# A change to a kernel

A Trainium2 kernel in Tile. Each change is traced through the code before it is run; then its result is given, and at the end why.

## The inputs

From the reference program:

~~~python
D_MODEL = 2048
BATCH = 1
SEQ = 256
DEPTH = 1
CTX_LEN = 256
GRID_W = 64
D_CONV = D_MODEL // 2
CONV_WIDTH = 31
CONV_PAD = (CONV_WIDTH - 1) // 2
D_HGRN = D_MODEL // 2
HGRN_HEAD_DIM = 128
HGRN_HEADS = D_HGRN // HGRN_HEAD_DIM
HGRN_CHUNK = 64
D_FF = 4 * D_MODEL
N_MOD = 6
EPS = 1e-6
D_IN = 5 * D_HGRN + 2 * D_CONV + 2 * D_MODEL
kernel_name = 'hybrid_conformer_hgrn2_diffusion_block'
_drawn_inputs = setup_inputs
def setup_inputs(seed: int = 0) -> dict:
    key = jax.random.key(seed)
    ks = jax.random.split(key, 24)
    f32 = jnp.float32
    def nrm(k, shape, scale):
        return jax.random.normal(k, shape, f32) * scale
    def gain(k, shape):
        return 1.0 + 0.05 * jax.random.normal(k, shape, f32)
    return {
        'x': nrm(ks[0], (BATCH, SEQ, D_MODEL), 1.0),
        'c': nrm(ks[1], (BATCH, D_MODEL), 1.0),
        'ctx': nrm(ks[2], (BATCH, CTX_LEN, D_MODEL), 1.0),
        'c_ctx': nrm(ks[3], (D_MODEL,), 1.0),
        'w_mod': nrm(ks[4], (DEPTH, D_MODEL, N_MOD * D_MODEL), 0.5 * D_MODEL ** -0.5),
        'b_mod': nrm(ks[5], (DEPTH, N_MOD * D_MODEL), 0.02),
        'norm_pre_mix': gain(ks[6], (DEPTH, D_MODEL)),
        'norm_post_mix': gain(ks[7], (DEPTH, D_MODEL)),
        'norm_pre_mlp': gain(ks[8], (DEPTH, D_MODEL)),
        'norm_post_mlp': gain(ks[9], (DEPTH, D_MODEL)),
        'w_in': nrm(ks[10], (DEPTH, D_MODEL, D_IN), D_MODEL ** -0.5),
        'conv_dw_w': nrm(ks[11], (DEPTH, CONV_WIDTH, D_CONV), CONV_WIDTH ** -0.5),
        'conv_dw_b': nrm(ks[12], (DEPTH, D_CONV), 0.02),
        'conv_ln_g': gain(ks[13], (DEPTH, D_CONV)),
        'conv_ln_b': nrm(ks[14], (DEPTH, D_CONV), 0.02),
        'conv_pw_w': nrm(ks[15], (DEPTH, D_CONV, D_MODEL), D_CONV ** -0.5),
        'hgrn_lb_logits': nrm(ks[16], (2, DEPTH + 1, D_HGRN), 0.5),
        'hgrn_norm_g': gain(ks[17], (DEPTH, D_HGRN)),
        'hgrn_out_w': nrm(ks[18], (DEPTH, D_HGRN, D_MODEL), D_HGRN ** -0.5),
        'w_out': nrm(ks[19], (DEPTH, D_MODEL, D_MODEL), D_MODEL ** -0.5),
        'mlp_w1': nrm(ks[20], (DEPTH, D_MODEL, D_FF), D_MODEL ** -0.5),
        'mlp_w2': nrm(ks[21], (DEPTH, D_FF, D_MODEL), D_FF ** -0.5),
    }
def setup_inputs(seed=0):
    import zlib
    import numpy as np
    out = dict(_drawn_inputs(seed))
    spreads = {}
    factors = {'ctx': 5.557,
     'c_ctx': 6.981,
     'norm_pre_mix': 3.022,
     'norm_post_mix': 3.584,
     'norm_pre_mlp': 3.554,
     'norm_post_mlp': 3.82,
     'conv_dw_b': 20.792,
     'conv_ln_g': 23.655,
     'conv_ln_b': 61.48,
     'hgrn_lb_logits': 6.371,
     'hgrn_norm_g': 5.442}
    for name, (base, spread) in spreads.items():
        noise = np.random.default_rng([zlib.crc32(name.encode()), seed]).standard_normal(out[name].shape)
        drawn = base * np.exp(spread * noise) if base else spread * noise
        out[name] = __import__('jax').numpy.asarray(drawn.astype(out[name].dtype))
    for name, factor in factors.items():
        out[name] = (out[name] * factor).astype(out[name].dtype)
    return out
~~~

## The kernel

This version passes the check below. Parts that the changes do not touch are left out, as marked.

~~~python
import collections
from contextlib import ExitStack
import numpy as np
import concourse.bass as bass
import concourse.tile as tile
from concourse import mybir
F32 = mybir.dt.float32
F32R = mybir.dt.float32r
I32 = mybir.dt.int32
U8 = mybir.dt.uint8
AF = mybir.ActivationFunctionType
ALU = mybir.AluOpType
P = 128
T = 256
D = 2048
KT = D // P
DH = 1024
NH = 8
CW = 31
PAD = 15
GW = 64
ROWS = T // GW
EPS = 1e-6
TW = 1024
PAGE = 1024
NPAGE = 30
AHEAD = 4
LAST = 3
FIRST = 3
END = 6
WARM = 28
PB = 4
LIVE = 3
RAWS = 5
KP = 12
WHOLE = 2
FETCH = 13
_PACK = [("c", 16), ("cc", 16), ("bmod", 96), ("g_pm", 16), ("g_pl", 16),
         ("dww", 8 * CW), ("dwb", 8), ("lng", 8), ("lnb", 8), ("lbl", 32), ("hng", 8), ("ident", 128)]
_OFF = {}
_o = 0
for _n, _w in _PACK:
    _OFF[_n] = (_o, _w)
    _o += _w
NPACK = _o
LEVELS = (1, 2, 4, 8, 16, 32)
class Stream:
    def __init__(self, kn):
        self.kn = kn
        self.items = []
        self.done = 0
        self.behind = []
        self.ready = collections.deque()
        self.raws = collections.deque()
        self.dma = None
    def add(self, ap, paged=False):
        self.items.append((ap, None, paged))
    def add_whole(self, ap, paged=False):
        self.items.append((ap, "whole", paged))
    def add_gemv(self, ap, fn):
        self.items.append((ap, fn, False))
    def fetch(self):
        ap, fn, paged = self.items[self.done + len(self.raws)]
        kn = self.kn
        if fn == "whole" and paged:
            raw = kn.page(F32, "rawpage")[:, :TW]
        else:
            raw = kn.wp.tile([P, TW], F32, name="raw", tag="raw", bufs=RAWS)
        with ExitStack() as after:
            if kn.queued is not None and self.dma is not None:
                after.enter_context(kn.tc.issue_after(self.dma.ins))
            self.dma = kn.nc.sync.dma_start(raw, ap)
        self.raws.append(raw)
    def fetch_to(self, n):
        while len(self.raws) < n:
            out = [fn == "whole" and paged for _, fn, paged in self.items[self.done:self.done + len(self.raws) + 1]]
            if out.count(False) > RAWS or out.count(True) > FETCH - RAWS:
                return
            self.fetch()
    def whole(self):
        self.fetch_to(1)
        self.done += 1
        return self.raws.popleft()
    def prepare(self, behind=()):
        self.fetch_to(1)
        ap, fn, paged = self.items[self.done]
# ... lines 87 to 96 left out
        else:
            hi = kn.wp.tile([P, TW], F32R, name="whi", tag="whi", bufs=AHEAD)
            lo = kn.wp.tile([P, TW], F32R, name="wlo", tag="wlo", bufs=AHEAD)
# ... lines 100 to 107 left out
        self.ready.append((hi, lo))
    def next(self, ahead=AHEAD):
        while len(self.ready) < ahead and self.done < len(self.items):
            self.prepare()
        while ahead > 1 and self.done < len(self.items) and self.items[self.done][1] is not None:
            self.prepare()
        return self.ready.popleft()
class Kernel:
    def __init__(self, ctx, tc, a, out):
# ... lines 117 to 120 left out
        self.wp = ctx.enter_context(tc.tile_pool(name="wp", bufs=1))
        self.pg = ctx.enter_context(tc.tile_pool(name="pg", bufs=1))
        self.sp = ctx.enter_context(tc.tile_pool(name="sp", bufs=1))
        self.cp = ctx.enter_context(tc.tile_pool(name="cp", bufs=1))
        self.dr = ctx.enter_context(tc.tile_pool(name="dr", bufs=1, space=bass.MemoryType.DRAM))
        self.ps = ctx.enter_context(tc.tile_pool(name="ps", bufs=1, space=bass.MemoryType.PSUM))
# ... lines 127 to 129 left out
        self.queued = None
    def push(self, gen):
        self.bg.append(gen)
        return gen
    def pump(self, us):
        self.credit = max(self.credit, min(self.credit + us, 2.5))
        for gen in list(self.bg)[:LIVE]:
            while self.credit > 0:
                try:
                    with self.tc.issue_after(self.los[-2].ins):
                        cost = next(gen)
                except StopIteration:
                    self.bg.remove(gen)
                    break
                if cost is None:
                    break
                self.credit -= abs(cost)
                if cost < 0:
                    break
    def finish(self, gen):
        while gen in self.bg:
            self.credit = 100.0
            self.pump(0.0)
        self.credit = 0.0
    def pe(self, fn, *args, **kw):
        with ExitStack() as after:
            if self.queued:
                after.enter_context(self.tc.issue_after(self.queued[-1]))
            ins = fn(*args, **kw)
        if self.queued is not None:
            self.queued.append(ins.ins)
        return ins
    def page(self, dt, name):
        return self.pg.tile([P, PAGE], dt, name=name, tag="page", bufs=NPAGE)
    def bank(self):
        return self.ps.tile([P, 512], F32, name="bank", tag="bank", bufs=8)
    def small(self, n, name):
        if n <= T:
            return self.sp.tile([P, T], F32, name=name, tag="t1", bufs=7)[:, :n]
        if n <= 512:
            return self.sp.tile([P, 512], F32, name=name, tag="t2", bufs=5)[:, :n]
        return self.page(F32, name)[:, :n]
    def at(self, pages, b, n=1):
        return pages[b // PB][:, (b % PB) * T:(b % PB + n) * T]
    def pages(self, n, dt, name):
        return [self.page(dt, f"{name}{j}") for j in range(n)]
    def parts(self, n, name):
        pages = [self.page(F32R, f"{name}{j}") for j in range(n // 2)]
        return [pages[b // 2][:, (b % 2) * 512:(b % 2 + 1) * 512] for b in range(n)]
    def operand(self, parts):
        return lambda k: (parts[k][:, :T], parts[k][:, T:], parts[k])
    def split_parts(self, src, parts, b, n):
        for j in range(n):
            self.split(src[:, j * T:(j + 1) * T], parts[b + j][:, :T], parts[b + j][:, T:])
    def total(self, acc, out):
        t = self.small(T, "terms")
        self.nc.scalar.copy(out=t, in_=acc[:, T:])
        self.nc.vector.tensor_tensor(out, acc[:, :T], t, op=ALU.add)
    def totals(self, accs, out):
        for j, acc in enumerate(accs):
            self.total(acc, out[:, j * T:(j + 1) * T])
        return out
    def split(self, src, hi, lo):
        return self.nc.scalar.activation(out=hi, in_=src, func=AF.Copy), self.nc.vector.tensor_tensor(lo, src, hi.bitcast(F32), op=ALU.subtract)
    def mm3(self, out, w, x, first, last):
        mm = self.nc.tensor.matmul
        self.pe(mm, out, w[0], x[0], start=first, stop=False)
        self.pe(mm, out, w[0], x[1], start=False, stop=False)
        self.pe(mm, out, w[1], x[0], start=False, stop=last)
    def mm2(self, bank, w, x, ks, nk):
        nc = self.nc
        cut = lambda i: slice(i * P, (i + 1) * P)
        for i, k in enumerate(ks):
            nc.tensor.matmul(bank, w[0][:, cut(i)], x(k)[2], start=(k == 0), stop=False)
        for i, k in enumerate(ks):
            nc.tensor.matmul(bank[:, T:], w[1][:, cut(i)], x(k)[0], start=False, stop=(k == nk - 1))
    def mm3r(self, out, x, w, first, last):
        mm = self.nc.tensor.matmul
        self.pe(mm, out, x[0], w[0], start=first, stop=False)
        self.pe(mm, out, x[0], w[1], start=False, stop=False)
        self.pe(mm, out, x[1], w[0], start=False, stop=last)
    def blocks(self, n, x, nk, evac, us, group=2, first=0):
        for b0 in range(first, first + n, group):
            accs = []
            for j in range(group):
                accs.append(self.bank())
                for h in range(nk // 8):
                    hi, lo = self.stream.next()
                    self.mm2(accs[j], (hi, lo), x, range(8 * h, 8 * h + 8), nk)
                    if h < nk // 8 - 1 or j < group - 1:
                        self.pump(us)
            evac(b0, accs)
            self.pump(us)
    def tokens(self, x, evac, us, end=False, nk=KT, groups=2, pairs=False, pre=None, halves=False, begin=None, turnwise=False):
        order = [(tb, j) for j in range(2) for tb in range(2)] if pairs else [(tb, j) for tb in range(2) for j in range(2)]
        def banks(g):
            accs = [self.bank() for _ in range(4)]
            def part(w, k, tb, j):
                xh, xl = x(k)[:2]
                t, c = slice(tb * P, (tb + 1) * P), slice(j * 512, (j + 1) * 512)
                self.mm3r(accs[2 * tb + j], (xh[:, t], xl[:, t]), (w[0][:, c], w[1][:, c]), k == 0, k == (nk - END if end and g == groups - 1 and halves and (tb, j) == order[-1] else nk) - 1)
            return accs, part
        ahead = nk // 2 if turnwise else 0
        begun = []
        for g in range(groups if ahead else 0):
            begun.append(banks(g))
            for k in range(ahead):
                if pre is not None:
                    pre(g, k)
                w = self.stream.next(AHEAD)
                for tb, j in order:
                    begun[g][1](w, k, tb, j)
                self.pump(us)
        for g in range(groups):
            last = end and g == groups - 1
            n = nk - (END if last else LAST)
            accs, part = begun[g] if ahead else banks(g)
            for k in range(ahead, n):
                if pre is not None:
                    pre(g, k)
                w = self.stream.next(AHEAD)
                for tb, j in order:
                    part(w, k, tb, j)
                self.pump(us)
            ws = [self.stream.next(min(AHEAD, nk - k) if last else AHEAD) for k in range(n, nk)]
            if last and begin is not None:
                next(begin)
                for tb, j in order[:3]:
                    for k, w in enumerate(ws):
                        part(w, n + k, tb, j)
                for tb, j in order[:3]:
                    evac(tb, 2 * g + j, accs[2 * tb + j])
                self.queued = []
                for k, w in enumerate(ws):
                    if k == END - 1:
                        next(begin)
                    part(w, n + k, 1, 1)
                next(begin)
# ... lines 268 to 287 left out
            self.pump(us)
    def cut(self, pages, tb, c):
        return pages[2 * tb + c // 2][:, (c % 2) * 512:(c % 2 + 1) * 512]
    def squares(self, out, src):
        junk = self.small(src.shape[-1], "junk")
        self.nc.scalar.activation(out=junk, in_=src, func=AF.Square, accum_out=out)
    def squares2(self, out, src):
        junk = self.small(512, "junk")
        h = src.shape[-1] // 2
        self.nc.scalar.activation(out=junk[:, :h], in_=src[:, :h], func=AF.Square, accum_out=out[:, 0:1])
        s = src[:, h:]
        self.nc.vector.scalar_tensor_tensor(junk[:, h:], s, 1.0, s, op0=ALU.mult, op1=ALU.mult, accum_out=out[:, 1:2])
    def rstd_tok(self, parts):
        r = self.cp.tile([P, 1], F32, name="rtok", tag="rtok", bufs=4)
        self.summed = self.nc.vector.tensor_reduce(r, parts, axis=mybir.AxisListType.X, op=ALU.add)
        return r, *self.rstd(r, r, 1.0 / D)
    def rstd(self, ms, out, scale):
        nc = self.nc
        sqrt = nc.scalar.activation(out=out, in_=ms, func=AF.Sqrt, scale=scale, bias=self.eps)
        return sqrt, nc.vector.reciprocal(out=out, in_=out)
    def run(self):
        nc, a = self.nc, self.a
        pack = self.cp.tile([P, NPACK], F32, name="pack")
# ... lines 311 to 314 left out
        self.mean = self.cp.tile([P, P], F32, name="mean")
        nc.vector.memset(self.mean, 1.0 / DH)
        self.ones_r = self.cp.tile([P, P], F32R, name="ones_r")
        nc.scalar.activation(out=self.ones_r, in_=self.mean, func=AF.Copy, scale=float(DH))
        self.eps = self.cp.tile([P, 1], F32, name="eps")
        nc.vector.memset(self.eps, EPS)
        self.vp = []
        self.modv = self.cp.tile([P, 2 * KT], F32, name="modv")
        self.dot = self.cp.tile([P, 64], F32, name="dot")
# ... lines 324 to 327 left out
        sc = self.cp.tile([P, 32], F32, name="silu_c")
# ... lines 329 to 333 left out
        self.lb = self.cp.tile([P, 16], F32, name="lb")
        self.lbm = self.cp.tile([P, 16], F32, name="lbm")
        mx = self.cp.tile([P, 16], F32, name="lb_mx")
        e2 = self.cp.tile([P, 32], F32, name="lb_e")
# ... lines 338 to 347 left out
        st = self.stream = Stream(self)
# ... lines 349 to 368 left out
        for i in range(2):
            for h in range(2):
                for k in range(KT):
                    gq.append((a["wm1"][(i * KT + k) * 2 + h], lambda raw, i=i, k=k, h=h: self.gemv(raw, i, k, h)))
        def gemv(n):
            for _ in range(n):
                if gq:
                    st.add_gemv(*gq.popleft())
        def w_in(b):
            for h in range(2):
                st.add(a["wi1"][2 * b + h])
        for j in range(9, 16):
            st.add(a["wi0"][j])
            gemv(2)
        for b in range(16, 24):
            w_in(b)
            gemv(1 + (b < 18))
        for h in range(1, 8):
            w_in(h)
            gemv(2)
            w_in(8 + h)
            gemv(2)
        for b in range(32):
            st.add(a["wi2"][b])
            gemv(b % 8 in (1, 4, 6))
        for b in range(80):
            st.add(a["wi2"][2 * KT + b])
            gemv(b > 45 and b % 6 == 0 or b < 16 and b % 3 == 1)
        for nm in ("who", "wpw"):
            for b in range(16):
                st.add(a[nm][b])
                gemv(b % 8 in (1, 4, 6))
        for b in range(32):
            st.add(a["wo"][b], paged=32 - END <= b < 32 - LAST)
            gemv(b % 2 and len(gq) > 2 * KT)
        assert len(gq) == 2 * KT
        def w1(q):
            for b in range(32):
                st.add(a["w1"][q * 32 + b], paged=q == 0 and 0 < b < FIRST)
                if b % 6 == 5:
                    gemv(1)
        def w2(q):
            for b in range(32):
                st.add(a["w2"][q * 32 + (b // 8 % 2 * 2 + b // 16) * 8 + b % 8], paged=q == 3 and 32 - END <= b < 32 - LAST)
                if b % 6 == 5:
                    gemv(1)
        for q in range(4):
            w1(q)
            w2(q)
        assert not gq
        bc = lambda r, n: r.rearrange("p (o t) -> p o t", o=1).broadcast_to([P, n, T])
        xt = [self.pages(4, F32, "x") for i in range(2)]
        xT = self.pages(8, F32, "xT")
        hp, hparts = [], [[], []]
        r4 = self.cp.tile([P, 4], F32, name="r4")
        first = self.cp.tile([P, 1], F32, name="first")
        ssq0 = self.cp.tile([P, 8], F32, name="ssq0")
# ... lines 426 to 434 left out
                self.pe(nc.tensor.transpose, out=ps[:, n * P:(n + 1) * P], in_=sc[:, i * KT + k:i * KT + k + 1].broadcast_to([P, P]), identity=v["ident"])
            nc.scalar.copy(out=srow[:, i * 512:(i + 1) * 512], in_=ps)
        st.fetch_to(FETCH)
        def block(k):
            return xT[k // 2][:, k % 2 * 512:(k % 2 + 1) * 512]
# ... lines 440 to 455 left out
                                self.pe(nc.tensor.transpose, out=ps[:, j * T + tb * P:j * T + (tb + 1) * P], in_=xt[i][2 * tb + h][:, o:o + P], identity=v["ident"])
# ... lines 457 to 471 left out
                    self.pe(nc.tensor.transpose, out=ps[:, o:o + P], in_=r4[:, 2 * i + tb:2 * i + tb + 1].broadcast_to([P, P]), identity=v["ident"])
            nc.vector.tensor_copy(rrow, ps)
        def normed(k, *behind):
            x = block(k)
            with ExitStack() as after:
                for ins in behind:
                    after.enter_context(self.tc.issue_after(ins.ins))
                self.last3 = nc.vector.tensor_tensor(x, x, rrow, op=ALU.mult)
        def hx(i):
            return self.operand(hparts[i])
        A = self.cp.tile([P, 2 * KT], F32, name="A")
        Av = A.rearrange("p (i k) -> p i k", i=2)
        B = self.cp.tile([P, 2 * KT], F32, name="B")
# ... lines 485 to 487 left out
        def both(k):
            pg = hp[k].rearrange("p (i s t) -> p s i t", i=2, s=2)
            return pg[:, 0], pg[:, 1]
        fq = collections.deque()
        bias1 = self.cp.tile([P, KT], F32, name="bias1")
# ... lines 493 to 506 left out
        def gates(accs):
            e = self.page(F32, "fg")
            for d, acc in enumerate(accs):
                o = e[:, 2 * d * T:2 * (d + 1) * T]
                if d:
                    o = bass.AP(o.tensor, o.offset + T, [o.ap[0], [-T, 2], [1, T]])
                    acc = acc.rearrange("p (i t) -> p i t", i=2)
                nc.scalar.activation(out=o, in_=acc, func=AF.Sigmoid)
            return e
        forget = forget()
        def modulate(k, ps, part):
            row = self.small(T, "row")
            with ExitStack() as after:
# ... lines 520 to 525 left out
                self.pe(nc.tensor.transpose, out=pt[:, j * P:(j + 1) * P], in_=row[:, j * P:(j + 1) * P], identity=v["ident"])
# ... lines 527 to 555 left out
        def sums(k, *behind):
            if k < WHOLE:
                return None
            part = self.cp.tile([P, 4], F32, name="part", tag="part", bufs=2)
# ... lines 560 to 571 left out
        def parts(q, *behind, lo=()):
            st.behind = [behind]
            st.prepare(lo)
            q.append(st.ready.popleft())
# ... lines 576 to 578 left out
        part = sums(0)
# ... lines 580 to 621 left out
        for _ in values:
            pass
        for _ in forget:
            pass
        self.queued = None
        masks = self.cp.tile([P, 6 * 64], U8, name="masks")
# ... lines 628 to 634 left out
        for _ in self.values(1, hx, st.next, vb):
            pass
        self.qp = self.pages(2, F32, "q")
        def ev_q(b, accs):
            acc = self.totals(accs, self.small(512, "sum"))
            sg = self.small(512, "sg")
            nc.scalar.activation(out=sg, in_=acc, func=AF.Sigmoid)
            nc.vector.scalar_tensor_tensor(self.at(self.qp, b, 2), acc, P ** -0.5, sg, op0=ALU.mult, op1=ALU.mult)
        self.blocks(8, hlat, KT, ev_q, 1.2)
        self.on = []
        self.osq = self.cp.tile([P, 2 * NH], F32, name="osq")
# ... lines 646 to 665 left out
        def ev_cg(tb, c, acc):
            nc.scalar.activation(out=cgp[tb][:, c * 512:(c + 1) * 512], in_=acc, func=AF.Sigmoid)
        def ev_cv(tb, c, acc):
            s = cgp[tb][:, c * 512:(c + 1) * 512]
            nc.vector.tensor_tensor(s, acc, s, op=ALU.mult)
        self.tokens(hlat, ev_cg, 1.1, groups=1)
        self.tokens(hlat, ev_cv, 1.1, groups=1)
        self.rp, self.cv = hparts[1][:NH], hparts[1][NH:]
        conv = self.push(self.conv(cgp))
        self.sg = self.pages(2, F32, "silu_g")
        def ev_g(tb, c, acc):
            s = self.sg[tb][:, c * 512:(c + 1) * 512]
            nc.scalar.activation(out=s, in_=acc, func=AF.Sigmoid)
            nc.vector.tensor_tensor(s, acc, s, op=ALU.mult)
        self.tokens(hlat, ev_g, 1.3, groups=1)
        for j in (1, 0):
            heads.append(self.readout(j))
            self.bg.appendleft(heads[-1])
        gp = [[None] * 4, [None] * 4]
        def ev_gate(i):
            def ev(tb, c, acc):
                if c % 2 == 0:
                    gp[i][2 * tb + c // 2] = self.page(F32, "gate")
                nc.scalar.activation(out=self.cut(gp[i], tb, c), in_=acc, func=AF.Sigmoid)
            return ev
        self.tokens(hlat, ev_gate(0), 1.3)
        self.tokens(hlat, ev_gate(1), 1.3)
        for g in heads:
            self.finish(g)
        def ev_ho(tb, c, acc):
            y = self.cut(gp[1], tb, c)
            nc.vector.tensor_tensor(y, acc, y, op=ALU.mult)
        self.tokens(self.operand(self.rp), ev_ho, 1.3, nk=8)
        self.finish(conv)
        zh, zl = self.pages(4, F32R, "zh"), self.pages(4, F32R, "zl")
        def ev_pw(tb, c, acc):
            z, y = self.cut(gp[0], tb, c), self.cut(gp[1], tb, c)
            nc.vector.tensor_tensor(z, acc, z, op=ALU.mult)
            nc.vector.tensor_tensor(z, z, y, op=ALU.add)
        def turn_z():
            for k in range(0, KT, 2):
                ps = self.bank()
                for j in range(2):
                    o = (k + j) % 8 * P
                    for tb in range(2):
                        nc.tensor.transpose(out=ps[:, j * T + tb * P:j * T + (tb + 1) * P], in_=gp[0][2 * tb + k // 8][:, o:o + P], identity=v["ident"])
                self.split(ps, self.at(zh, k, 2), self.at(zl, k, 2))
                yield
        zturn = turn_z()
        def pre_pw(g, k):
            for _ in range(2 * (g == 1 and k > 2)):
                next(zturn)
        def pre_wo(g, k):
            if g == 0 and 2 < k < 7:
                next(zturn)
            if g == 0 and 7 < k < 12:
                j = k - 8
                with self.tc.issue_after(self.los[-1].ins):
                    nc.gpsimd.dma_start(xr[j][:, :TW], a["x"][(j // 2) * P:(j // 2 + 1) * P, (j % 2) * TW:(j % 2 + 1) * TW])
        self.tokens(self.operand(self.cv), ev_pw, 1.3, nk=8, pairs=True, pre=pre_pw)
        xr = self.pages(4, F32, "xr")
        yp = self.pages(4, F32, "y")
        mv = self.modv.rearrange("p (i k) -> p i k", k=KT)
        ssq = self.cp.tile([P, 9], F32, name="ssq")
        def gain_row(i, c):
            self.finish(self.grow_gen[i, c // 2])
            return self.grow[i, c // 2][:, (c % 2) * 512:(c % 2 + 1) * 512]
        ssq2 = self.cp.tile([P, 4], F32, name="ssq2")
        sx, sxy, syy = (self.cp.tile([P, n], F32, name=f"s{n}{m}") for m, n in enumerate((4, 4, 5)))
        A2 = self.cp.tile([P, KT], F32, name="A2")
        def gained(tb, c, acc):
            nc.vector.tensor_tensor(self.cut(yp, tb, c), acc, gain_row(0, c), op=ALU.mult)
        less, more = (self.cp.tile([P, 1], F32, name=f"sxx{n}") for n in range(2))
        def square(out, src):
            nc.vector.scalar_tensor_tensor(self.small(src.shape[-1], "junk"), src, 1.0, src, op0=ALU.mult, op1=ALU.mult, accum_out=out)
        def ev_wo(tb, c, acc):
            x, y, q = self.cut(xr, tb, c), self.cut(yp, tb, c), ssq[:, 4 * tb + c:4 * tb + c + 1]
            if (tb, c) == (1, 3):
                self.last4 = ev_last(x, y, q, acc)
                return
            self.squares(q, acc)
            if (tb, c) == (0, 0):
                nc.scalar.activation(out=first, in_=ssq[:, 0:1], func=AF.Sqrt)
            if c < 3:
                gained(tb, c, acc)
                if tb:
                    with ExitStack() as after:
                        if c == 2:
                            after.enter_context(self.tc.issue_after(self.scaled.ins))
                        dotted = dot(x, y, c)
                        if c == 2:
                            after.enter_context(self.tc.issue_after(dotted.ins))
                            self.scale(1)
                    self.squares(syy[:, c:c + 1], y)
                if (tb, c) == (1, 0):
                    for i in range(4):
                        self.squares(sx[:, i:i + 1], self.cut(xr, 1, i))
                    txx = total(sx)[0]
                    nc.vector.tensor_scalar(out=less, in0=txx, scalar1=-1.0, scalar2=None, op0=ALU.mult)
                    nc.vector.tensor_scalar(out=more, in0=txx, scalar1=1.0 / D, scalar2=EPS, op0=ALU.mult, op1=ALU.add)
                return
            nc.vector.scalar_tensor_tensor(A2, mv[:, 1], 1.0, v["g_pl"], op0=ALU.add, op1=ALU.mult)
            r = self.rstd_tok(ssq[:, 0:4])[0]
            with self.tc.issue_after(self.summed.ins):
                gained(tb, c, acc)
            for i in range(4):
                x1 = self.cut(xr, tb, i)
                nc.vector.scalar_tensor_tensor(x1, self.cut(yp, tb, i), r, x1, op0=ALU.mult, op1=ALU.add)
                self.squares(ssq2[:, i:i + 1], x1)
            r = self.rstd_tok(ssq2)[0]
            self.scaled = scale(0, 0, r)
            self.scale = lambda i: scale(0, i, r)
        def dot(x, y, c):
            return nc.vector.scalar_tensor_tensor(self.small(512, "junk"), y, 2.0, x, op0=ALU.mult, op1=ALU.mult, accum_out=sxy[:, c:c + 1])
        def scale(tb, i, r, s=slice(0, 512)):
            return nc.vector.tensor_scalar(out=self.cut(yp, tb, i)[:, s], in0=self.cut(xr, tb, i)[:, s], scalar1=r, scalar2=None, op0=ALU.mult)
        def total(parts):
            out = self.cp.tile([P, 1], F32, name="total", tag="total", bufs=4)
            return out, nc.vector.tensor_reduce(out, parts, axis=mybir.AxisListType.X, op=ALU.add)
        def ev_last(x, y, q, acc):
# ... lines 786 to 796 left out
            t, u = (self.cp.tile([P, 1], F32, name=f"u{n}") for n in range(2))
# ... lines 798 to 800 left out
            r2 = self.cp.tile([P, 1], F32, name="r2")
            nc.scalar.activation(out=r2, in_=u, func=AF.Sqrt, scale=1.0 / D, bias=more)
            nc.vector.reciprocal(out=r2, in_=r2)
            d2, d12 = (self.small(P, f"diag{n}") for n in range(2))
            made = [nc.scalar.activation(out=d2, in_=v["ident"], func=AF.Copy, scale=r2),
                    nc.vector.tensor_scalar(out=d12, in0=v["ident"], scalar1=r, scalar2=r2, op0=ALU.mult, op1=ALU.mult)]
            self.diags = d2, d12
            def add(i, s, scaled=True):
                x1 = self.cut(xr, 1, i)[:, s]
                nc.vector.scalar_tensor_tensor(x1, self.cut(yp, 1, i)[:, s], r, x1, op0=ALU.mult, op1=ALU.add)
                return scaled and scale(1, i, r2, s)
            with self.tc.issue_after(made[1].ins):
                self.made = add(0, slice(T, 512))
            self.add = add
            yield made
        zx = lambda k: (self.at(zh, k), self.at(zl, k))
        h2 = self.parts(KT, "h2")
        h2x = self.operand(h2)
        y2 = self.pages(4, F32, "y2")
        hid = {}
        begun = self.first_up(yp, xr, A2, mv[:, 0], h2)
        self.tokens(zx, ev_wo, 1.4, end=True, pre=pre_wo, begin=begun)
        turns = {0: [self.push(self.turn_hidden(hid, 0, self.hidden))]}
        def up(q):
            def ev(tb, c, acc):
                if c % 2 == 0:
                    self.hidden[tb] = self.page(F32, "turned")
                r = self.small(512, "relu")
                nc.scalar.activation(out=r, in_=acc, func=AF.Relu)
                sq = self.small(512, "rsq")
                nc.scalar.activation(out=sq, in_=r, func=AF.Square)
                self.turn_blocks(self.hidden[tb], c % 2, sq)
                if (tb, c % 2) == (1, 1):
                    turns.setdefault(q, []).append(self.push(self.turn_hidden(hid, q, list(self.hidden))))
            self.hidden = [None, None]
            self.tokens(h2x, ev, 1.4, groups=2 if q else 1)
            self.finish(turns[q][0])
        def gained2(yp, tb, c, s=slice(0, 512)):
            nc.vector.tensor_tensor(self.cut(yp, tb, c)[:, s], self.cut(y2, tb, c)[:, s], gain_row(1, c)[:, s], op=ALU.mult)
        def down(q):
            uh_, ul_ = hid[q]
            def pre(g, k):
                if (g, k) == (1, 6):
                    self.finish(turns[q][1])
            def ev(tb, c, acc):
                y = self.cut(y2, tb, c)
                if q == 0:
                    nc.scalar.copy(out=y, in_=acc)
                    return
                end = (tb, c) == (1, 3) and q == 3
                nc.vector.tensor_tensor(y, acc[0] if end else acc, y, op=ALU.add)
                if q < 3:
                    return
                if not end:
                    self.squares(ssq[:, 4 * tb + c:4 * tb + c + 1], y)
                    gained2(yp, tb, c)
                else:
                    for h in range(2):
                        s, o = slice(h * T, (h + 1) * T), ssq[:, 7 + h:8 + h]
                        nc.vector.tensor_tensor(y[:, s], acc[1 + h], y[:, s], op=ALU.add)
                        if h == 0:
                            self.squares(o, y[:, s])
                            gained2(yp, tb, c, s)
                        else:
                            nc.vector.scalar_tensor_tensor(self.small(T, "junk"), y[:, s], 1.0, y[:, s], op0=ALU.mult, op1=ALU.mult, accum_out=o)
                if c < 3:
                    return
                r = self.rstd_tok(ssq[:, 4 * tb:4 + 5 * tb])[0]
                if end:
                    with self.tc.issue_after(self.summed.ins):
                        gained2(yp, tb, c, s)
                for i in range(4):
                    x1, o = self.cut(xr, tb, i), self.out[tb * P:(tb + 1) * P, i * 512:(i + 1) * 512]
                    if end and i == 0:
                        halves = [(self.bank()[:, :T], slice(h * T, (h + 1) * T)) for h in range(2)]
                        for ps, s in halves:
                            nc.tensor.matmul(ps, v["ident"], x1[:, s], start=True, stop=False)
                        self.warm(10)
                        diag = self.small(P, "diag")
                        nc.scalar.activation(out=diag, in_=v["ident"], func=AF.Copy, scale=r)
                        for ps, s in halves:
                            nc.tensor.matmul(ps, diag, self.cut(yp, tb, i)[:, s], start=False, stop=True)
                        for ps, s in halves:
                            nc.scalar.copy(out=x1[:, s], in_=ps)
                            nc.scalar.dma_start(o[:, s], x1[:, s])
                        continue
                    for s in (slice(0, T), slice(T, 512)) if end and i in (1, 3) else (slice(0, 512),):
                        nc.vector.scalar_tensor_tensor(x1[:, s], self.cut(yp, tb, i)[:, s], r, x1[:, s], op0=ALU.mult, op1=ALU.add)
                        nc.sync.dma_start(o[:, s], x1[:, s])
            yp = self.pages(4, F32, "gained") if q == 3 else None
            self.tokens(lambda k: (self.at(uh_, k), self.at(ul_, k)), ev, 1.4, end=q == 3, halves=q == 3, pre=pre, turnwise=True)
        for q in range(4):
            up(q)
            down(q)
    def first_up(self, y, x, A, B, h2):
        nc, st = self.nc, self.stream
        ident = self.v["ident"]
        cols = lambda k: (A[:, k:k + 1], B[:, k:k + 1])
        toks = [slice(0, P), slice(P, T)]
        ws = {}
        def load(k, *behind, lo=()):
            st.behind = [behind] if behind else []
            st.prepare(lo)
            ws[k] = st.ready.popleft()
        def put(o, k, tb):
            return self.pe(nc.tensor.transpose, out=o, in_=y[2 * tb + k // 8][:, k % 8 * P:(k % 8 + 1) * P], identity=ident)
        def high(k, tb, ps):
            a, b = cols(k)
            return nc.scalar.activation(out=h2[k][:, toks[tb]], in_=ps, func=AF.Identity, scale=a, bias=b)
        def low(k, tb, t):
            return nc.vector.tensor_tensor(h2[k][:, T:][:, toks[tb]], t, h2[k][:, toks[tb]].bitcast(F32), op=ALU.subtract)
        def full(ps, k):
            a, b = cols(k)
            t = self.small(ps.shape[-1], "turned")
            return t, nc.scalar.activation(out=t, in_=ps, func=AF.Identity, scale=a, bias=b)
        def mm(k, tb, j, term):
            x_, w_ = ((0, 0), (0, 1), (1, 0))[term]
            self.pe(nc.tensor.matmul, accs[tb][j], h2[k][:, x_ * T:(x_ + 1) * T][:, toks[tb]], ws[k][w_][:, j * 512:(j + 1) * 512],
                    start=(k == 0 and term == 0), stop=(k == KT - 1 and term == 2))
        def row(k, tb, terms=(0, 1, 2)):
            for j in range(2):
                for term in terms:
                    mm(k, tb, j, term)
# ... lines 924 to 930 left out
        accs = [[self.bank() for j in range(2)] for tb in range(2)]
# ... lines 932 to 988 left out
        load(FIRST, last, lo=[moved])
# ... lines 990 to 1015 left out
        for tb in range(2):
# ... lines 1017 to 1022 left out
    def split_at(self, src, parts, t):
        return self.split(src, parts[:, t], parts[:, T:][:, t])
    def turn_blocks(self, page, j, src):
        out = page[:, :TW].rearrange("p (j b r) -> p b j r", j=4, b=8)[:, 4 * j:4 * j + 4]
        self.nc.vector.transpose(out=out, in_=src.rearrange("p (b j r) -> p b j r", b=4, j=4))
    def turn_hidden(self, hid, q, pages):
        nc = self.nc
        parts = hid.setdefault(q, ([], []))
        back = []
        for tb in range(2):
            back.append(self.swapped(pages[tb]))
        for _ in range(10):
            yield None
        new = [[self.page(F32R, f"hid{n}") for i in range(2)] for n in "hl"]
        for p, pages in zip(parts, new):
            p.extend(pages)
        for tb in range(2):
            for n in range(2):
                src = back[tb].rearrange("p (i b r) -> p b i r", i=4, b=8)[:, PB * n:PB * n + PB]
                hi, lo = (pages[n][:, :TW].rearrange("p (b t i r) -> p b t i r", b=PB, t=2, i=4)[:, :, tb] for pages in new)
                with self.tc.issue_after(self.his[-1].ins):
                    self.split(src, hi, lo)
            yield 1.4
    def warm(self, n=WARM):
        ps = self.bank()
        for _ in range(n):
            self.pe(self.nc.tensor.matmul, ps[:, :P], self.ones_r, self.ones_r, start=True, stop=True)
    def swapped(self, page):
        return self.brought(self.sent(page))
    def sent(self, page):
        there = self.dr.tile([P, TW], F32, name="there", tag="there", bufs=4)
        self.nc.gpsimd.dma_start(there, page[:, :TW])
        return there
    def brought(self, there):
        back = self.page(F32, "back")[:, :TW]
        for j in range(4):
            self.nc.gpsimd.dma_start(back[32 * j:32 * j + 32].rearrange("c (i f) -> c i f", i=4),
                                     there[:, j * T:(j + 1) * T].rearrange("(i c) f -> c i f", i=4))
        return back
    def gemv(self, raw, i, k, h):
        nc = self.nc
        if k == 0:
            self.accv = self.page(F32, "gacc")
        acc = self.accv[:, :TW]
        s = self.sc[:, k:k + 1]
        if k == 0:
            nc.vector.tensor_scalar(out=acc, in0=raw, scalar1=s, scalar2=None, op0=ALU.mult)
        else:
            nc.vector.scalar_tensor_tensor(acc, raw, s, acc, op0=ALU.mult, op1=ALU.add)
        if k == KT - 1:
            gen = self.gain_row(acc, i, h)
            self.bg.appendleft(gen)
            self.grow_gen[i, h] = gen
    def dots(self, raw, j, b):
        nc = self.nc
        if b == 0:
            self.srow = self.silu_row()
        if (j, b) == (0, 20):
            self.load_row(1)
        nc.vector.scalar_tensor_tensor(raw, raw, 1.0, self.srow, op0=ALU.mult, op1=ALU.mult, accum_out=self.dot[:, 32 * j + b:32 * j + b + 1])
        if (j, b) == (1, 31):
            o = 3 * KT
            nc.vector.tensor_tensor(self.dot[:, 0:32], self.dot[:, 0:32], self.dot[:, 32:64], op=ALU.add)
            nc.vector.tensor_tensor(self.modv, self.dot[:, 0:32], self.v["bmod"][:, o:o + 32], op=ALU.add)
    def load_row(self, j):
        self.crow = self.page(F32, "silu_row")[:, :TW]
        with self.tc.issue_after(self.stream.dma.ins):
            self.nc.sync.dma_start(self.crow, self.a["crow"][j:j + 1, :].partition_broadcast(P))
    def silu_row(self):
        nc = self.nc
        row = self.crow
        for i in range(2):
            s = row[:, i * 512:(i + 1) * 512]
            t = self.small(512, "sig")
            nc.scalar.activation(out=t, in_=s, func=AF.Sigmoid)
            nc.vector.tensor_tensor(s, s, t, op=ALU.mult)
        return row
    def gain_row(self, acc, i, h):
        nc = self.nc
        r = 2 * i + h
        two = self.cp.tile([P, 32], F32, name="gsum", tag="gsum", bufs=1)
        bg = self.cp.tile([32, 64], F32, name="gbias", tag="gbias", bufs=1)
        for n, nm in enumerate(("bgain", "gain")):
# ... lines 1106 to 1115 left out
        there = self.dr.tile([P, 32], F32, name="gsums", tag="gsums", bufs=2)
        nc.gpsimd.dma_start(there, two[:, 0:32])
        back = self.cp.tile([32, 4 * 32], F32, name="gback", tag="gback", bufs=1)
        nc.gpsimd.dma_start(back.rearrange("i (b n) -> i b n", b=4), there.rearrange("(b i) n -> i b n", b=4))
        for _ in range(5 if (i, h) == (0, 1) else 9):
            yield None
        whole = self.cp.tile([32, 32], F32, name="gwhole", tag="gwhole", bufs=1)
# ... lines 1123 to 1127 left out
        line = self.dr.tile([1, TW], F32, name="gline", tag="gline", bufs=2)
# ... lines 1129 to 1131 left out
        for _ in range(5):
            yield None
    def values(self, ch, hx, tiles, begun=None):
        nc = self.nc
        accs = [self.bank() for _ in range(4)]
# ... lines 1137 to 1143 left out
                def small_terms(o, t, xl):
                    self.pe(nc.tensor.matmul, o, xl[:, t], hi[:, s], start=False, stop=last)
# ... lines 1146 to 1166 left out
        pages = self.pages(2, F32, "v1")
# ... lines 1168 to 1180 left out
    def head(self, h, e, vp):
        nc = self.nc
        ev = e[:, :TW].rearrange("p (i t) -> p i t", t=T)
# ... lines 1184 to 1190 left out
        x6 = self.sp.tile([P, 6 * T], F32, name="x6", tag="x6", bufs=2)
# ... lines 1192 to 1202 left out
        near2 = near.rearrange("p (b t) -> p b t", b=2)
        def halves(o, step, n, m):
            return bass.AP(x6.tensor, x6.offset + o, [x6.ap[0], [2 * m, n // (2 * m)], [step + m, 2], [1, m]])
        def side(name, o, step, m, t=None):
            t = self.small(T, name) if t is None else t
            nc.scalar.copy(out=t.rearrange("p (n s m) -> p n s m", s=2, m=m), in_=halves(o, step, T, m))
            return t
        def decay(m):
            lo = x6[:, 0:3 * T].rearrange("p (n w) -> p n w", w=2 * m)[:, :, 0:m]
            hi = x6[:, 3 * T:6 * T].rearrange("p (n w) -> p n w", w=2 * m)[:, :, m:2 * m]
            d = e[:, 0:4 * T].rearrange("p (n w) -> p n w", w=2 * m)
            nb = 3 * T // (2 * m)
            no = T // (2 * m)
            nc.vector.tensor_tensor(lo, lo, d[:, 0:nb, m:m + 1].broadcast_to([P, nb, m]), op=ALU.mult)
            nc.vector.tensor_tensor(hi, hi, d[:, no:no + nb, 0:1].broadcast_to([P, nb, m]), op=ALU.mult)
            if m < 128:
                nc.vector.tensor_tensor(d[:, :, 0:1], d[:, :, 0:1], d[:, :, m:m + 1], op=ALU.mult)
# ... lines 1220 to 1261 left out
        ends = self.cp.tile([P, 4], F32, name="ends", tag="ends", bufs=3)
# ... lines 1263 to 1268 left out
        there = self.dr.tile([P, 6 * P], F32, name="kthere", tag="kthere", bufs=2)
# ... lines 1270 to 1283 left out
        for _ in range(7):
            yield None
        c = (h % 4) * P
        ps, near = self.bank(), self.bank()
        for o, b, i, tb in ((ps[:, 0:P], 0, 1, 0), (ps[:, P:2 * P], 1, 1, 1), (ps[:, 2 * P:3 * P], 4, 1, 0), (ps[:, 3 * P:4 * P], 5, 1, 1),
                            (near[:, 0:P], 2, 0, 0), (near[:, P:2 * P], 3, 0, 1)):
            nc.tensor.matmul(o, kt[b], vp[i][:, tb * 512 + c:tb * 512 + c + P], start=True, stop=True)
        st = self.small(512, "state")
# ... lines 1292 to 1300 left out
        for tb in range(2):
# ... lines 1302 to 1310 left out
        for tb in range(2):
# ... lines 1312 to 1332 left out
        for _ in range(8):
# ... lines 1334 to 1341 left out
    def conv(self, ut):
# ... lines 1343 to 1345 left out
        RW = GW + 2 * PAD
# ... lines 1347 to 1352 left out
        for tb in range(2):
# ... lines 1354 to 1359 left out
        for tb in range(2):
# ... lines 1361 to 1364 left out
        for _ in range(8):
# ... lines 1366 to 1389 left out
        def sums(src, both):
            nc.vector.tensor_tensor(both[:, :TW], src[0][:, :TW], src[1][:, :TW], op=ALU.add)
            nc.vector.tensor_tensor(both[:, :512], both[:, :512], both[:, 512:TW], op=ALU.add)
            red = self.small(T, "lnred")
            nc.vector.tensor_tensor(red, both[:, :T], both[:, T:512], op=ALU.add)
            return red
        def mean(red):
            m = self.bank()
            nc.tensor.matmul(m[:, :T], self.mean, red, start=True, stop=True)
            return m
# ... lines 1400 to 1434 left out
_IN = [("pack", (P, NPACK), F32), ("x", (T, D), F32), ("ctx", (T, D), F32), ("bgain", (4, TW), F32), ("gain", (4, TW), F32), ("masks", (P, 6 * 64), I32),
       ("wms", (WHOLE * KT // 4, P, TW), F32), ("wm0", ((KT - WHOLE) * KP // 4, P, TW), F32), ("wmd", (KT - WHOLE, P, TW), F32), ("crow", (2, TW), F32), ("wmt", (64, P, TW), F32), ("wm1", (64, P, TW), F32), ("wi0", (16, P, TW), F32), ("wf0", (4, P, TW), F32), ("wi1", (48, P, TW), F32),
       ("wi2", (112, P, TW), F32),        ("wpw", (16, P, TW), F32), ("who", (16, P, TW), F32), ("wo", (32, P, TW), F32), ("w1", (128, P, TW), F32), ("w2", (128, P, TW), F32)]
def _masks():
    s, t = np.arange(P)[:, None] % 64, np.arange(64)[None, :]
    out = []
    for m in LEVELS:
        out.append((s // (2 * m) == t // (2 * m)) & (s // m != t // m))
    return np.concatenate([o.astype(np.int32) for o in out], axis=1)
def kernel(x, c, ctx, c_ctx, w_mod, b_mod, norm_pre_mix, norm_post_mix, norm_pre_mlp, norm_post_mlp,
# ... lines 1445 to 1450 left out
    def cb(w):
        w = f(w)
        kt, n = w.shape[0] // P, w.shape[1] // P
        return w.reshape(kt // 8, 8, P, n, P).transpose(3, 0, 2, 1, 4).reshape(-1, P, TW)
    def rows(w):
        n = w.shape[0] // P
        return w.reshape(n, P, 2, TW).transpose(2, 0, 1, 3).reshape(-1, P, TW)
    def row(w):
        w = f(w)
        return w.reshape(8, 2, P, w.shape[1] // 512, 512).transpose(3, 0, 2, 1, 4).reshape(-1, P, TW)
    def by_block(w):
        n = w.shape[0] // P
        return w.reshape(n // 4, 4, P, 2, KT, P)[:, :, :, ::-1].transpose(4, 0, 2, 1, 3, 5).reshape(-1, P, TW)
# ... lines 1464 to 1496 left out
    a = {n: nc.dram_tensor(n, s, dt, kind="ExternalInput").ap() for n, s, dt in _IN}
    out = nc.dram_tensor("out", (T, D), F32, kind="ExternalOutput").ap()
# ... lines 1499 to 1504 left out
~~~

## The check

Each version is built for the chip and then run in the instruction-level simulator with its race detector on. The run must end, and the outputs must be finite and agree with the reference within bounds. A version can fail by a data race, a semaphore race, a deadlock, NaN or inf, wrong values, a read of memory that it has not written, or a refusal by the build. The simulator fills memory that was never written with NaN and refuses most reads of bytes that still belong to an earlier tile. Tile gives a tile its slot at its first write; tiles of one tag take their slots in the order in which the code first writes them, while other ready work may be reordered; a deadlock over slots is found when the kernel is built. The race detector takes semaphore waits and drains, with what follows from them, as order. Queue order serves between TensorE's matmuls and transposes, except in the row-tile case below; on another engine it does not order a compute instruction's write after an earlier compute instruction's read, whatever the distance. It also counts as data races, when nothing orders them, two engines on one PSUM bank and 32-partition quadrant, reads included; two matmuls from different row tiles of one tiling mode into one bank and quadrant; and two Pool instructions in which different Q7 cores both read or both write the same 16 partitions, the cores being counted from each operand's start partition. A wait on an engine's compute instruction covers its earlier compute instructions. Most reads of SBUF or PSUM bytes last written under another tensor's name are refused, padding included.

## Change 1, to the kernel above

~~~diff
--- before.py
+++ after.py
@@ -34,6 +34,7 @@
 RAWS = 5
 KP = 12
 WHOLE = 2
+WO_AHEAD = (8, 5)
 FETCH = 13
 _PACK = [("c", 16), ("cc", 16), ("bmod", 96), ("g_pm", 16), ("g_pl", 16),
          ("dww", 8 * CW), ("dwb", 8), ("lng", 8), ("lnb", 8), ("lbl", 32), ("hng", 8), ("ident", 128)]
@@ -220,7 +221,7 @@
                         self.pump(us)
             evac(b0, accs)
             self.pump(us)
-    def tokens(self, x, evac, us, end=False, nk=KT, groups=2, pairs=False, pre=None, halves=False, begin=None, turnwise=False):
+    def tokens(self, x, evac, us, end=False, nk=KT, groups=2, pairs=False, pre=None, halves=False, begin=None, ahead=(0, 0)):
         order = [(tb, j) for j in range(2) for tb in range(2)] if pairs else [(tb, j) for tb in range(2) for j in range(2)]
         def banks(g):
             accs = [self.bank() for _ in range(4)]
@@ -229,11 +230,10 @@
                 t, c = slice(tb * P, (tb + 1) * P), slice(j * 512, (j + 1) * 512)
                 self.mm3r(accs[2 * tb + j], (xh[:, t], xl[:, t]), (w[0][:, c], w[1][:, c]), k == 0, k == (nk - END if end and g == groups - 1 and halves and (tb, j) == order[-1] else nk) - 1)
             return accs, part
-        ahead = nk // 2 if turnwise else 0
         begun = []
-        for g in range(groups if ahead else 0):
+        for g in range(groups if ahead[0] else 0):
             begun.append(banks(g))
-            for k in range(ahead):
+            for k in range(ahead[g]):
                 if pre is not None:
                     pre(g, k)
                 w = self.stream.next(AHEAD)
@@ -243,8 +243,8 @@
         for g in range(groups):
             last = end and g == groups - 1
             n = nk - (END if last else LAST)
-            accs, part = begun[g] if ahead else banks(g)
-            for k in range(ahead, n):
+            accs, part = begun[g] if begun else banks(g)
+            for k in range(ahead[g], n):
                 if pre is not None:
                     pre(g, k)
                 w = self.stream.next(AHEAD)
@@ -394,12 +394,14 @@
         for b in range(80):
             st.add(a["wi2"][2 * KT + b])
             gemv(b > 45 and b % 6 == 0 or b < 16 and b % 3 == 1)
-        for nm in ("who", "wpw"):
-            for b in range(16):
-                st.add(a[nm][b])
-                gemv(b % 8 in (1, 4, 6))
-        for b in range(32):
-            st.add(a["wo"][b], paged=32 - END <= b < 32 - LAST)
+        for g in range(2):
+            for nm in ("who", "wpw"):
+                for b in range(8):
+                    st.add(a[nm][8 * g + b])
+                    gemv(b in (1, 4, 6))
+        order = [(g, k) for first, last in (((0, 0), WO_AHEAD), (WO_AHEAD, (KT, KT))) for g in range(2) for k in range(first[g], last[g])]
+        for b, (g, k) in enumerate(order):
+            st.add(a["wo"][KT * g + k], paged=32 - END <= b < 32 - LAST)
             gemv(b % 2 and len(gq) > 2 * KT)
         assert len(gq) == 2 * KT
         def w1(q):
@@ -695,34 +697,33 @@
         def ev_ho(tb, c, acc):
             y = self.cut(gp[1], tb, c)
             nc.vector.tensor_tensor(y, acc, y, op=ALU.mult)
-        self.tokens(self.operand(self.rp), ev_ho, 1.3, nk=8)
-        self.finish(conv)
-        zh, zl = self.pages(4, F32R, "zh"), self.pages(4, F32R, "zl")
+        zparts, zturns, flips = {}, [], [None, None]
         def ev_pw(tb, c, acc):
             z, y = self.cut(gp[0], tb, c), self.cut(gp[1], tb, c)
             nc.vector.tensor_tensor(z, acc, z, op=ALU.mult)
             nc.vector.tensor_tensor(z, z, y, op=ALU.add)
-        def turn_z():
-            for k in range(0, KT, 2):
-                ps = self.bank()
-                for j in range(2):
-                    o = (k + j) % 8 * P
-                    for tb in range(2):
-                        nc.tensor.transpose(out=ps[:, j * T + tb * P:j * T + (tb + 1) * P], in_=gp[0][2 * tb + k // 8][:, o:o + P], identity=v["ident"])
-                self.split(ps, self.at(zh, k, 2), self.at(zl, k, 2))
-                yield
-        zturn = turn_z()
-        def pre_pw(g, k):
-            for _ in range(2 * (g == 1 and k > 2)):
-                next(zturn)
+            if c % 2 == 0:
+                flips[tb] = self.page(F32, "zflip")
+            self.turn_blocks(flips[tb], c % 2, z)
+            if (tb, c % 2) == (1, 1):
+                zturns.append(self.push(self.turn_hidden(zparts, 0, list(flips))))
+        def at_group(g, ev):
+            return lambda tb, c, acc: ev(tb, 2 * g + c, acc)
+        for g in range(2):
+            self.tokens(self.operand(self.rp), at_group(g, ev_ho), 1.3, nk=8, groups=1)
+            if g == 0:
+                self.finish(conv)
+            self.tokens(self.operand(self.cv), at_group(g, ev_pw), 1.3, nk=8, groups=1, pairs=True)
+        self.finish(zturns[0])
         def pre_wo(g, k):
-            if g == 0 and 2 < k < 7:
-                next(zturn)
-            if g == 0 and 7 < k < 12:
-                j = k - 8
+            if (g, k) == (0, KT // 2):
+                self.finish(zturns[1])
+            if g == 1 and k < 4:
+                j = (k + 2) % 4
                 with self.tc.issue_after(self.los[-1].ins):
                     nc.gpsimd.dma_start(xr[j][:, :TW], a["x"][(j // 2) * P:(j // 2 + 1) * P, (j % 2) * TW:(j % 2 + 1) * TW])
-        self.tokens(self.operand(self.cv), ev_pw, 1.3, nk=8, pairs=True, pre=pre_pw)
+            if g == 0 and k > 8:
+                self.squares(sx[:, k - 9:k - 8], self.cut(xr, 1, k - 9))
         xr = self.pages(4, F32, "xr")
         yp = self.pages(4, F32, "y")
         mv = self.modv.rearrange("p (i k) -> p i k", k=KT)
@@ -758,8 +759,6 @@
                             self.scale(1)
                     self.squares(syy[:, c:c + 1], y)
                 if (tb, c) == (1, 0):
-                    for i in range(4):
-                        self.squares(sx[:, i:i + 1], self.cut(xr, 1, i))
                     txx = total(sx)[0]
                     nc.vector.tensor_scalar(out=less, in0=txx, scalar1=-1.0, scalar2=None, op0=ALU.mult)
                     nc.vector.tensor_scalar(out=more, in0=txx, scalar1=1.0 / D, scalar2=EPS, op0=ALU.mult, op1=ALU.add)
@@ -813,13 +812,13 @@
                 self.made = add(0, slice(T, 512))
             self.add = add
             yield made
-        zx = lambda k: (self.at(zh, k), self.at(zl, k))
+        zx = lambda k: tuple(self.at(pages, k) for pages in zparts[0])
         h2 = self.parts(KT, "h2")
         h2x = self.operand(h2)
         y2 = self.pages(4, F32, "y2")
         hid = {}
         begun = self.first_up(yp, xr, A2, mv[:, 0], h2)
-        self.tokens(zx, ev_wo, 1.4, end=True, pre=pre_wo, begin=begun)
+        self.tokens(zx, ev_wo, 1.4, end=True, pre=pre_wo, begin=begun, ahead=WO_AHEAD)
         turns = {0: [self.push(self.turn_hidden(hid, 0, self.hidden))]}
         def up(q):
             def ev(tb, c, acc):
@@ -888,7 +887,7 @@
                         nc.vector.scalar_tensor_tensor(x1[:, s], self.cut(yp, tb, i)[:, s], r, x1[:, s], op0=ALU.mult, op1=ALU.add)
                         nc.sync.dma_start(o[:, s], x1[:, s])
             yp = self.pages(4, F32, "gained") if q == 3 else None
-            self.tokens(lambda k: (self.at(uh_, k), self.at(ul_, k)), ev, 1.4, end=q == 3, halves=q == 3, pre=pre, turnwise=True)
+            self.tokens(lambda k: (self.at(uh_, k), self.at(ul_, k)), ev, 1.4, end=q == 3, halves=q == 3, pre=pre, ahead=(KT // 2, KT // 2))
         for q in range(4):
             up(q)
             down(q)
~~~

### Trace

**Step 1, the hunks in order.**
- `WO_AHEAD = (8, 5)` is a new constant.
- `tokens` takes `ahead=(0, 0)` in place of `turnwise`. The first loop runs `range(ahead[g])` and the second starts at `ahead[g]`. This touches PSUM tag `bank`, 8 slots.
- The stream order becomes who g0, wpw g0, who g1, wpw g1, then `wo` by a built `order`.
- The z turn moves from PE transposes into `zh`/`zl` to `turn_blocks` plus `turn_hidden`. This touches tag `page` (30 slots) and DRAM tag `there` (`bufs=4`).
- `pre_wo` loads `xr` at g 1, k 0 to 3, and squares it at g 0, k above 8. The squares leave `ev_wo`.
- `zx` reads `zparts[0]`, and the `wo` call gets `ahead=WO_AHEAD`.
- `down` passes `ahead=(KT // 2, KT // 2)`.

**Step 2, weight order against use.** For `wo`, `order` yields g0 k0..7 (b 0..7), g1 k0..4 (b 8..12), g0 k8..15 (b 13..20) and g1 k5..15 (b 21..31). `tokens` uses g0 k0..7, then g1 k0..4. Next come g0 k8..12 with `ws` for 13..15, then g1 k5..9 with `ws` for 10..15. The two agree item for item. The row `a["wo"][KT * g + k]` fits `rows`, which puts the column half outermost with 16 row blocks in each. The paged items b 26..28 are g1 k10..12, the first of the tail of `END = 6`, as before. For who and wpw, `8 * g + b` is half g, row b, and the calls alternate ho, pw, ho, pw with `groups=1`, nk 8. The gemv count there is 4 x 3 = 12. Before, it was 2 x 16 items at 3 per 8, also 12, so `assert len(gq) == 2 * KT` is as reachable as before.

**Step 3, `tokens` by hand.** With the default, `ahead[0]` is 0, `begun` stays empty, and `banks(g)` is called in the loop from k 0. For `down`, (8, 8) gives the old trips. For `wo`, each k of each group runs once; k 0 carries `start=True` and k 15 the stop. Accumulation spans the break, but each group owns four whole banks, so the flag clear of one does not reach the other's bits. The Trainium skill's PSUM page limits that clear to the output's bank and quadrants. Part of `tokens` is left out; nothing printed there needs an integer `ahead`.

**Step 4, do eight held banks starve something?** From g1 k0 until g0 is evacuated, all 8 slots are taken. Who asks for a bank then? `turn_z`, which did, is gone. `turn_hidden` calls `page`, `dr.tile` and `split`, with no `bank()`. The heads are finished before ho, and conv is finished after ho g0. `gain_row` can be live, and its body is partly left out. Its printed lines use `cp` and DRAM tiles. For i = 1, the 16th gemv falls at w2(1) b 5, since five gemvs run per 32-item block and 15 precede it. That generator is therefore pumped inside `down`'s own eight-bank stretch, and that version builds. After g0's evacuation four banks return before `next(begin)`, so `first_up` finds the same number free as before.

**Step 5, the turn of z.** `ev_pw` writes z in `gp[0]`, and `turn_blocks` reads that [128, 512] F32 slice. The VectorE reads SBUF and writes 32x32 blocks to an SBUF page, a legal form. With `pairs`, the printed order ends at (1, 1). The evacuation loop itself is left out, but `order` lists j outer, so both `flips` have both halves if it follows `order`. `list(flips)` copies the references, so group 1's new pages do not replace group 0's.

Is the layout what `at` expects? Feature 128b + 32j + c at token 32i + r goes to row 32i + c, column 256j + 32b + r, with b counting 0..7. `brought` takes `[(i c), f]` to row 32j + c, column 256i + 32b + r. The split output is `(b t i r)`: block b at 256b, token 128t + 32i + r. That is `at(pages, k)` with `T = 256`. Two pages per turn hold 8 blocks; group 0 gives k 0..7, group 1 gives k 8..15.

**Step 6, are those pages present when read?** `self.finish(zturns[0])` runs before the `wo` call. The ahead trips read k up to 7 and 4, hence only the first two pages of each list. At (0, 8), `self.finish(zturns[1])` runs before `part` calls `x(8)`. Group 1 then starts at k 5, later in the code. Could turn 1 extend the lists first? Turn 0 was pushed earlier and pumped through ho g1 and pw g1; both wait ten yields, so turn 0 stays ahead. Its DMA round trip is a dependence through tile `there`, for which Tile emits the semaphores.

**Step 7, ho and pw data.** ho g0 writes `gp[1]` columns c 0, 1 through `at_group`, and pw g0 reads the same c. `self.cv` is read first by pw g0, after `self.finish(conv)`. `self.rp` is still read by ho g1, and no printed line writes it after the heads are finished.

**Step 8, `xr` and `sx`.** At g1 k0..3, j is 2, 3, 0, 1, so all four pages are loaded, tb 1 first. The squares at g0 k 9, 10, 11, 12 write `sx` columns 0..3; g0's loop ends at n = 13, so k 12 is reached. They read `cut(xr, 1, 0..3)`, which is pages 2 and 3, written in code before. `total(sx)` at (1, 0) follows in the evacuation of g0, with all four columns written. The names `xr` and `sx` are bound before `tokens` calls `pre_wo`. ScalarE reads SBUF with `accum_out` in F32, legal.

**Step 9, page slots.** During ho g1: gates 8, rp and cv 16 (a page for each part of `hparts[1]`), flips and back 2 to 4, plus perhaps three for gain rows and the gemv accumulator. During the `wo` ahead trips: z 8, xr 4, turn 1's flips and back 4. In the tail the z pages for k from 10 up are 4, with xr 4, y 4, h2 8 and the paged weights as before. The new lifetimes do not exceed the old shape of the tail. `there` needs two DRAM tiles per turn, outside the `page` slots.

**Step 10, weighing.** Every stream item, bank and page traced has its writer before its reader. The riskiest new access is `zx(8)` in group 0, whose pages come from a background generator; `if (g, k) == (0, KT // 2): self.finish(zturns[1])` closes it. The remaining doubt is a bank or page demand in the unseen part of `gain_row` during the eight-bank stretch. The forecast is that the version passes.

Verdict before the run: it passes the check (chance of passing: 83 in 100).

### Result

The version passed the check.

## Why change 1 passed

A near version read memory that it had not written, or went out of bounds:

~~~text
RuntimeError: Attempt to read data for sbuf tensor s40_7429 (id: 1163) accessed memory that's partially uninitialized
~~~

From that version to this one:

~~~diff
--- before.py
+++ after.py
@@ -720,8 +720,9 @@
                 self.finish(zturns[1])
             if g == 1 and k < 4:
+                j = (k + 2) % 4
                 with self.tc.issue_after(self.los[-1].ins):
-                    nc.gpsimd.dma_start(xr[k][:, :TW], a["x"][(k // 2) * P:(k // 2 + 1) * P, (k % 2) * TW:(k % 2 + 1) * TW])
-            if g == 0 and k > 11:
-                self.squares(sx[:, k - 12:k - 11], self.cut(xr, 1, k - 12))
+                    nc.gpsimd.dma_start(xr[j][:, :TW], a["x"][(j // 2) * P:(j // 2 + 1) * P, (j % 2) * TW:(j % 2 + 1) * TW])
+            if g == 0 and k > 8:
+                self.squares(sx[:, k - 9:k - 8], self.cut(xr, 1, k - 9))
         xr = self.pages(4, F32, "xr")
         yp = self.pages(4, F32, "y")
~~~

The easiest place to break was the row of partial sums `sx`. The change moves its four squares out of `ev_wo` into `pre_wo`, which runs only where `tokens` calls `pre(g, k)`. With `WO_AHEAD = (8, 5)`, `LAST = 3` and KT = 16, group 0 calls it for k 0..7 and then 8..12. The weights for k 13..15 come from `ws`, outside the printed loop that calls `pre`.

`if g == 0 and k > 8:` therefore fires at k = 9, 10, 11, 12 and writes columns 0..3, all before `total(sx)` in the evacuation of (1, 0). They read pages 2 and 3 of `xr`, which `j = (k + 2) % 4` loads at g1 k 0 and 1, in the ahead trips.

The near version had `k > 11` with `k - 12`. Only k = 12 qualified, so column 0 alone was written. `total(sx)` then reduced four columns, three of them unwritten. The message names `s40`, and `name=f"s{n}{m}"` with n = 4, m = 0 is `sx`; "partially uninitialized" fits one column of four. The rule, that most reads of never-written memory are refused, this reduction's included, comes from the check and the message. The near version's different `xr` order cannot explain it: its four loads also stood at g1 k 0..3, before k 12.

The trace in hindsight. The forecast was right. Step 8 decided it: it took g0's end at n = 13 from step 2's trips, and matched k 9..12 to `sx` columns 0..3 before `total(sx)`. Recounted: g0 k 8..12, g1 k 5..9, paged items k 10..12 of g1, 12 gemvs in who and wpw, the 16th later gemv at w2(1) b 5. Step 10 named `zx(8)` as the riskiest access; the `sx` count was the one that broke nearby. Steps 3, 4 and 5 rest partly on left-out lines of `tokens` and `gain_row`, and step 9 asserted its final comparison without a full total. The pass settles the doubts over bank and page slots as to the build; the chip was not run.

To carry over. When per-iteration work moves into a callback, list the exact iterations that call it, leaving out a tail served by another loop, and check that they write every column a later reduction reads.
